# A change to a kernel

A Trainium2 kernel in raw Bass. Each change is traced through the code before it is run; then its result is given, and at the end why.

## The inputs

From the reference program:

~~~python
D_MODEL = 1024
BATCH = 1
SEQ = 256
DEPTH = 2
GRID_W = 64
CTX_LEN = 256
N_MIXERS = 4
Q_BLOCK = 128
ROPE_BASE = 10000.0
EPS = 1e-6
ADA_CHUNKS = 6
RET_HEADS = 4
RET_DK = D_MODEL // RET_HEADS
RET_DV = 2 * RET_DK
RET_CHUNK = 128
DIFF_HEADS = 8
DIFF_DH = D_MODEL // (2 * DIFF_HEADS)
DIFF_DV = 2 * DIFF_DH
NA_HEADS = 16
NA_DH = D_MODEL // NA_HEADS
NA_WIN_H = 8
NA_WIN_W = 16
MLA_HEADS = 16
MLA_Q_RANK = 256
MLA_KV_RANK = 128
MLA_NOPE = 64
MLA_ROPE = 32
MLA_V = 64
MLA_QK = MLA_NOPE + MLA_ROPE
FFN_HIDDEN = -(-8 * D_MODEL // (3 * 256)) * 256
N_MIXERS_2 = 2
D_FF = 4 * D_MODEL
CONV_WIDTH = 31
CONV_DIM = D_MODEL
MLSTM_INNER = 2 * D_MODEL
MLSTM_HEADS = 4
MLSTM_HEAD_DIM = MLSTM_INNER // MLSTM_HEADS
QKV_CONV_WIDTH = 5
CHUNK = 128
N_A = (DEPTH + 1) // 2
N_B = DEPTH // 2
ALPHA = (2 * DEPTH) ** 0.25
BETA = (8 * DEPTH) ** -0.25
LN_EPS = 1e-5
_drawn_inputs = setup_inputs
def setup_inputs(seed=0):
    out = dict(first_inputs(seed))
    for name, value in second_inputs(seed + 1).items():
        if name != "x":
            out[name + "_2"] = value
    return out
def setup_inputs(seed=0):
    import zlib
    import numpy as np
    out = dict(_drawn_inputs(seed))
    spreads = {}
    factors = {'ret_norm_g': 8.0,
     'diff_q_norm_g': 8.0,
     'diff_k_norm_g': 8.0,
     'diff_lambda': 8.0,
     'diff_subln_g': 24.052,
     'ada_b_2': 2.995,
     'conv_b_pw1_2': 8.0,
     'conv_b_dw_2': 8.0,
     'conv_ln_g_2': 35.719,
     'conv_ln_b_2': 41.824,
     'conv_b_pw2_2': 22.635,
     'ml_b_conv_2': 8.0,
     'ml_b_o_2': 26.115,
     'ml_gn_g_2': 28.546,
     'ml_skip_2': 28.586}
    for name, (base, spread) in spreads.items():
        noise = np.random.default_rng([zlib.crc32(name.encode()), seed]).standard_normal(out[name].shape)
        drawn = base * np.exp(spread * noise) if base else spread * noise
        out[name] = __import__('jax').numpy.asarray(drawn.astype(out[name].dtype))
    for name, factor in factors.items():
        out[name] = (out[name] * factor).astype(out[name].dtype)
    return out
~~~

## The kernel

This version passes the check below. Parts that the changes do not touch are left out, as marked.

~~~python
import math
from contextlib import ExitStack
import numpy as np
import concourse.bass as bass
from concourse import mybir
P = 128
D = 1024
LAT = 256
CTX = 256
TOK = LAT + CTX
DC = D // P
GRID_W = 64
RET_HEADS, RET_DK, RET_DV = 4, 256, 512
DIFF_HEADS, DIFF_DH, DIFF_DV = 8, 64, 128
# ... lines 15 to 17 left out
CONV_W, CONV_ROWS = 31, LAT // GRID_W
POOL_TAPS, TAP_RING = 11, 5
PE_TAPS = 5
DVE_TAPS = CONV_W - POOL_TAPS - PE_TAPS
# ... lines 22 to 34 left out
EPS, LN_EPS = 1e-6, 1e-5
ADA_TILES = 48
PHASES = [("ret_qk", 16), ("ret_v", 16), ("ret_g", 16), ("ret_out", 16), ("ffn0_in", 44), ("ffn0_out", 22),
# ... lines 38 to 42 left out
FIRST = {}
# ... lines 44 to 48 left out
COUNT = dict(PHASES)
# ... lines 50 to 60 left out
SLOTS = 4
LOOKAHEAD = SLOTS - 1
ADA_FIRST = 16
ADA_VECTOR = 11
VEC_LAYOUT = [("ret_norm_g", 16), ("diff_q_g", 1), ("diff_k_g", 1), ("subln_g", 1), ("ada_b", 4 * ADA_TILES),
# ... lines 66 to 72 stand in the diff
    VEC[_name] = _n
    _n += _count
N_VEC = _n
def program(nc, weights, ada, c_rows_d, x_t, ctx2_t, vecs_d, consts_d, ret_rope_d, ret_decay_d, diff_tab_d, lam_d,
# ... lines 77 to 82 left out
    MUL, ADD, SUB, MAX, MIN = ALU.mult, ALU.add, ALU.subtract, ALU.max, ALU.min
    ctx = ExitStack()
    with ctx:
        base = (nc.sbuf_base + 31) // 32 * 32
        def at(name, shape, offset, dt=F32):
            return nc.alloc_sbuf_tensor_at(name, shape, dt, offset=base + offset)
        K = 1024
# ... lines 90 to 92 left out
        X = at("x_res", [P, DC, TOK], 48 * K)
        H_AT, ARENA, TMP_AT, CONST_AT = 64 * K, 96 * K, 192 * K, 202 * K
        HHI = at("h_hi", [P, DC, TOK], H_AT, F32R)
        HLO = at("h_lo", [P, DC, TOK], H_AT + 16 * K, F32R)
        TMP = at("tmp", [P, 2560], TMP_AT)
        IDENT = at("ident", [P, P], CONST_AT)
        ONES = at("ones", [P, P], CONST_AT + 512)
        MOD = at("mod", [P, 4 * 2 * ADA_TILES], CONST_AT + 1024)
        VECS = at("vecs", [P, N_VEC], CONST_AT + 1024 + 1536)
        FUSE_AT = CONST_AT + 1024 + 1536 + 4 * (N_VEC + N_VEC % 8)
        FUSE = at("fuse", [P, 6 * DC], FUSE_AT)
        CELL = at("cell", [P, 2], FUSE_AT + 6 * DC * 4)
        assert base + FUSE_AT + 6 * DC * 4 + 8 <= nc.sbuf_usable_end
        def ada_area(name, offset):
            return (at(f"ada_junk_{name}", [P, 1024], offset), at(f"ada_ring_{name}", [P, 2, 1024], offset + 4 * K),
# ... lines 108 to 111 left out
        AREA_B, AREA_E, AREA_F = (ada_area("b", H_AT), ada_area("e", ARENA + 44 * K), ada_area("f", ARENA + 64 * K))
# ... lines 113 to 123 left out
        RSTAT = at("ret_stat", [P, 32], H_AT + 30 * K)
# ... lines 125 to 131 left out
        DQ = at("diff_q", [P, 8, LAT], ARENA)
        DK = at("diff_k", [P, 8, TOK], ARENA + 8 * K)
# ... lines 134 to 148 left out
        DCOL = at("diff_col", [P, 64], ARENA + 88 * K)
        CIN = at("conv_in", [P, 8, CONV_IN], ARENA)
        CTAP = at("conv_taps", [P, TAP_RING, CONV_OUT], ARENA + 20 * K)
        CACC = at("conv_acc", [P, 4, CONV_OUT], ARENA + 48 * K)
        CACCP = at("conv_acc_pool", [P, 2, CONV_OUT], ARENA + 58 * K)
        CZ = at("conv_z", [P, 8, TOK], ARENA + 32 * K)
# ... lines 155 to 193 left out
        PS = [ctx.enter_context(nc.psum_tensor(f"bank{i}", [P, 512], F32)) for i in range(8)]
        sems = {}
        def S(name):
            if name not in sems:
                sems[name] = ctx.enter_context(nc.semaphore(name))
            return sems[name]
        raw_full = [S(f"raw_full{s}") for s in range(SLOTS)]
        ada_full = [S(f"ada_full{s}") for s in range(2)]
        def vec(name, c=0, n=1):
            return VECS[:, VEC[name] + c:VEC[name] + c + n]
        def mod(layer, chunk, c, stream):
            a = layer * 2 * ADA_TILES + (chunk * DC + c) * 2 + stream
            return MOD[:, a:a + 1]
        STREAMS = ((0, slice(0, LAT)), (1, slice(LAT, TOK)))
        def streams(T):
            return STREAMS[:T // LAT]
        def tmp(i, n=512):
            return TMP[:, 512 * i:512 * i + n]
        def hbuf(c, n=512):
            return tmp((0, 1, 3, 4)[c % 4], n)
# ... lines 214 to 226 left out
        def bank_ready(eng, ph, o, group=0):
# ... lines 228 to 241 left out
        def _(sp):
# ... lines 243 to 253 left out
            def rows_and_ada(g, layer, area):
                first = 0 if layer < 2 else 2
# ... lines 256 to 288 left out
            sp.dma_start(x_spill, X[:, :, :]).then_inc(S("stored"), 16)
            sp.wait_ge(S("stored"), 32)
            sp.wait_ge(S("raw_done"), 2 * DC)
# ... lines 292 to 297 left out
            sp.dma_start(X[:, :, :], x_spill).then_inc(S("x_back"), 16)
# ... lines 299 to 315 left out
            sp.dma_start(out_d, X[:, :, 0:LAT]).then_inc(S("stored"), 16)
            sp.wait_ge(S("stored"), 48)
        @block.gpsimd
        def _(pool):
            pool.dma_start(VECS[:, :], vecs_d).then_inc(S("vecs_in"), 16)
            pool.dma_start(X[:, :, :], x_t).then_inc(S("x_in"), 16)
# ... lines 322 to 348 stand in the diff
                pool.wait_ge(S("dqk_rot"), u + 1)
# ... lines 350 to 352 left out
            for h in range(DIFF_HEADS):
# ... lines 354 to 365 stand in the diff
                acc = CACCP[:, p % 2, :]
                for j in range(1, POOL_TAPS):
                    n = POOL_TAPS * p + j
                    pool.wait_ge(S("tap_done"), n + 1)
                    first = CTAP[:, (n - 1) % TAP_RING, :] if j == 1 else acc
                    own(pool.tensor_tensor(acc, first, CTAP[:, n % TAP_RING, :], ADD))
            def relu_lo(j, T):
                for n in range(2):
                    def tile(t, i, s, done=16 * (2 * j + n)):
                        pool.wait_ge(S("m_sq_done"), t + (done + 1))
                        pool.wait_ge(S("m_hi_done"), t + (done + 1))
# ... lines 377 to 385 stand in the diff
            pool.wait_ge(S("z_spilled"), 16)
# ... lines 387 to 393 left out
            pool.wait_ge(S("tile_done"), FIRST["ml_k"] + COUNT["ml_k"])
# ... lines 395 to 409 left out
            for c in range(MLC):
# ... lines 411 to 417 stand in the diff
            mm = nc.tensor.matmul
# ... lines 419 to 424 left out
            def gemm_rows(ph, T, m, free, body=8, granted=0, upd0=None, before=None, after=None):
                g0, kinds = FIRST[ph], len(free)
                for name in free:
                    pe.sem_inc(S(name), 8 // kinds)
                def tile(t, i, s):
                    slot, bank = (g0 + s) % SLOTS, s % 8
                    pe.wait_ge(S("w_lo_done"), t + (g0 + 1))
# ... lines 432 to 438 left out
                for s in range(LOOKAHEAD):
                    pe.wait_ge(S("w_lo_done"), g0 + s + 1)
                    pe.wait_ge(S(free[s % kinds]), granted + s // kinds + 1)
                if upd0 is not None:
                    pe.wait_ge(S("x_upd"), upd0 + LOOKAHEAD)
                for k in range(DC):
                    pe.wait_ge(S("h_lo_done"), m * DC + k + 1)
# ... lines 446 to 465 left out
            def gemm_cols(ph, T, hi, lo, ready, ready_base, bank_left=None):
                g0, n = FIRST[ph], COUNT[ph]
                for k in range(n):
                    slot = (g0 + k) % SLOTS
                    pe.wait_ge(S("w_lo_done"), g0 + k + 1)
                    pe.wait_ge(S(ready), ready_base + k + 1)
# ... lines 472 to 479 left out
            def gemm_tokens(ph, group, n_k, hi, lo, n_t, bank0, first_wait):
                g0 = FIRST[ph] + group * n_k
                for k in range(n_k):
                    slot = (g0 + k) % SLOTS
                    pe.wait_ge(S("w_lo_done"), g0 + k + 1)
                    for t in range(n_t):
                        tok = slice(t * P, (t + 1) * P)
                        for half in range(2):
                            if k == 0:
                                first_wait(2 * t + half)
# ... lines 490 to 494 left out
            def square_sums(q, T, bank):
                for c in range(DC):
                    pe.wait_ge(S("sq_done"), q * DC + c + 1)
                    mm(PS[bank][:, 0:T], ONES[:, :], tmp(3 + c % 2, T), start=c == 0, stop=c == DC - 1)\
                        .then_inc(S("sq_used"), 1)
            def feature_sums(z, T, ready, ready_base, bank):
                for c in range(DC):
                    pe.wait_ge(S(ready), ready_base + c + 1)
# ... lines 503 to 507 left out
            for n in range(ADA_VECTOR, ADA_FIRST):
                pe.wait_ge(S(f"ada_first{n // 4}"), 16 * 4)
                col = 2 * (n - ADA_VECTOR)
                for k in range(DC):
# ... lines 512 to 518 stand in the diff
                    if grp == 0:
                        pe.wait_ge(S("qk_free"), 8 + 8 + b + 1)
                    elif b == 0:
                        pe.wait_ge(S("v_free"), 8)
                gemm_tokens("ret_v", grp, 8, HHI, HLO, 4, 0, rv_free)
# ... lines 524 to 558 left out
            gemm_cols("ret_out", TOK, YHI, YLO, "ret_y_lo_done", 0)
# ... lines 560 to 566 stand in the diff
                fhi, flo = (FHI, FLO) if layer == 0 else (FHI1, FLO1)
                gemm_cols(f"ffn{layer}_out", T, fhi, flo, "f_lo_done", FFN_C * layer)
# ... lines 569 to 575 stand in the diff
                    for a in range(LOOKAHEAD):
                        pe.wait_ge(S("w_lo_done"), g0 + a + 1)
                    for k in range(DC):
                        pe.wait_ge(S("h_lo_done"), 2 * DC + k + 1)
# ... lines 580 to 584 left out
                elif LOOKAHEAD <= t < 16:
                    T = TOK if t < 8 else LAT
                    slot = (g0 + t) % SLOTS
                    pe.wait_ge(S("w_lo_done"), g0 + t + 1)
# ... lines 589 to 605 left out
                if 0 <= u < 16:
# ... lines 607 to 609 left out
                    src = DK[:, u, 0:LAT] if u < 8 else DQ[:, u - 8, :]
                    mm(PS[6 + u % 2][:, 0:LAT], D_ROT, src, start=True, stop=True).then_inc(S("dqk_rot"), 1)
# ... lines 612 to 662 left out
            def conv_taps(t):
# ... lines 664 to 668 left out
                for out0, rows, in0, pitch, n in ((0, CONV_ROWS, 0, ROW_PADDED, GRID_W), (LAT, 1, CONV_CTX, CTX, CTX)):
                    for j in range(PE_TAPS):
                        first = in0 + DVE_TAPS + j
                        last = mm(PS[2 * p % 8][:, out0:out0 + rows * n], CDIAG[:, p % 2, j, :],
                                  CIN[:, p, first:first + rows * pitch].rearrange("p (r w) -> p r w", w=pitch)[:, :, 0:n],
                                  start=j == 0, stop=j == PE_TAPS - 1)
                last.then_inc(S("conv_pe_done"), 1)
            gemm_rows("pw1", TOK, 4, ["pw1_gate_free", "pw1_a_free"], 16, before=conv_bank_left, after=conv_taps)
# ... lines 677 to 688 stand in the diff
                    gemm_cols(f"mlp{j}{half}_out", T, MHI, MLO, "mlp_free", before + 8,
# ... lines 690 to 696 stand in the diff
            gemm_rows("up_z", LAT, 6, ["z_free"])
# ... lines 698 to 727 left out
            def gemm_inner(ph, grp, x_base, kdone):
                g0 = FIRST[ph] + 16 * grp
                for k in range(MLC):
                    slot = (g0 + k) % SLOTS
                    pe.wait_ge(S("w_lo_done"), g0 + k + 1)
# ... lines 733 to 828 left out
        def _(act):
            def f(out, in_, func, **kw):
                return nc.scalar.activation(out, in_, func, **kw)
            own = Chain(act, S("act_own"))
            def hi(n, slot, first=False):
                act.wait_ge(raw_full[slot], raw_full_value(n, slot))
                if not first:
                    act.wait_ge(S("tile_done"), n - LOOKAHEAD)
                f(WHI[:, slot, :], RAW[:, slot, :], ACT.Copy).then_inc(S("w_hi_done"), 1)
            def hi_ahead(ph, t, s):
                n0 = FIRST[ph] + LOOKAHEAD
# ... lines 840 to 858 stand in the diff
                act.wait_ge(S("ls_u"), q + 1)
# ... lines 860 to 862 left out
            f(vec("c_cols", 0, 2 * DC), vec("c_cols", 0, 2 * DC), ACT.Silu).then_inc(S("silu_c_done"), 1)
            f(C_ROWS[:, 0:2, :], C_ROWS[:, 0:2, :], ACT.Silu).then_inc(S("silu_c_done"), 1)
            act.wait_ge(S("x_in"), 16)
            for c in range(DC):
# ... lines 867 to 877 stand in the diff
                hi_ahead("ret_qk", t, t)
# ... lines 879 to 893 left out
            for h in range(RET_HEADS):
# ... lines 895 to 899 left out
                for t in range(4):
                    n = 4 * h + t
                    st = 16 * (t % 2)
                    act.wait_ge(S("ret_var"), n + 1)
                    f(RSTAT[:, st + 9:st + 10], RSTAT[:, st + 8:st + 9], ACT.Sqrt).then_inc(S("ret_std"), 1)
# ... lines 905 to 907 left out
                    f(ON[:, t % 2, :], PS[3 + t][:, :], ACT.Identity, scale=RSTAT[:, st + 10:st + 11],
                      bias=RSTAT[:, st + 11:st + 12]).then_inc(S("on_done"), 1)
            act.wait_ge(S("ret_y_done"), 16)
            for c in range(16):
                f(YHI[:, c, :], RG[:, c, :], ACT.Copy).then_inc(S("ret_y_hi_done"), 1)
# ... lines 913 to 919 stand in the diff
                    hi_ahead(ph, t, s)
                    p = i * 4 + s // 2
                    if s % 2 == 0:
                        act.wait_ge(S("tile_done"), t + (FIRST[ph] + 1))
                        act.wait_ge(S(f"ffn{layer}_g_free"), p + 3)
                        f(tmp(3 + s // 2 % 2, T), PS[s][:, 0:T], ACT.Silu).then_inc(S(f"ffn{layer}_a_free"), 1)
                    else:
                        act.wait_ge(S(f"ffn{layer}_g_free"), p + 5)
                        f(fhi[:, p, 0:T], tmp(s // 2 % 2, T), ACT.Copy).then_inc(S("f_hi_done"), 1)
                tiles(act, COUNT[ph], 8, tile)
# ... lines 930 to 936 stand in the diff
                    hi_ahead("diff_qk", t, t)
# ... lines 938 to 943 left out
                    f(DRAWB[:, t % 4, 0:T], PS[t % 4][:, 0:T], ACT.Copy).then_inc(S("dqk_raw"), 1)
                u = t - 1
                if 0 <= u < 16:
                    T = TOK if u < 8 else LAT
                    act.wait_ge(S("dqk_var"), u + 1)
                    f(DRST[:, u % 2, 0:T], DRST[:, u % 2, 0:T], ACT.Sqrt).then_inc(S("dqk_std"), 1)
            for k in range(8):
                hi_ahead("diff_v", k, k)
            for b in range(1, 8, 2):
                bank_ready(act, "diff_v", b)
                f(DV[:, b // 2, 512:1024], PS[b][:, :], ACT.Copy).then_inc(S("v_free"), 1)
            act.wait_ge(S("lam_dot"), 1)
            f(DCOL[:, 2:4], DCOL[:, 2:4], ACT.Exp).then_inc(S("lam_exp"), 1)
            scale = DIFF_DH ** -0.5
            for u in range(16 + 2):
                if u < 16:
                    for m in range(2):
# ... lines 961 to 964 left out
                        f(DE[:, u % 2, m, :], PS[2 * (u % 2) + m][:, :], ACT.Exp, scale=scale,
                          bias=DCOL[:, col:col + 1], accum_out=DCOL[:, col + 4:col + 5]).then_inc(S("d_exp"), 1)
                a = u - 2
                if 0 <= a < 16:
# ... lines 969 to 971 left out
                    f(DPT[:, a % 2, :], PS[4 + a % 2][:, :], ACT.Copy).then_inc(S("d_pt"), 1)
            for h in range(DIFF_HEADS + 1):
# ... lines 974 to 979 left out
                if 0 <= g:
                    act.wait_ge(S("do_var"), g + 1)
                    f(tmp(1 + g % 2, LAT), tmp(1 + g % 2, LAT), ACT.Sqrt).then_inc(S("do_std"), 1)
            for h in range(DIFF_HEADS):
                act.wait_ge(S("do_norm"), h + 1)
# ... lines 985 to 991 stand in the diff
                f(CZ[:, p, 0:LAT].rearrange("p (r w) -> p r w", w=GRID_W),
                  acc[:, 0:CONV_CTX].rearrange("p (r w) -> p r w", w=ROW_PADDED)[:, :, 0:GRID_W],
                  ACT.Identity, bias=vec("b_dw", p))
                f(CZ[:, p, LAT:TOK], acc[:, CONV_CTX:CONV_CTX + CTX], ACT.Identity, bias=vec("b_dw", p))\
# ... lines 996 to 1003 left out
            for t in range(16):
                p, bank = t // 2, t % 8
# ... lines 1006 to 1011 left out
                else:
                    act.wait_ge(S("pw1_a_free"), 4 + p + 1)
                    for j in range(POOL_TAPS):
# ... lines 1015 to 1019 left out
                        f(CTAP[:, n % TAP_RING, :], CIN[:, p, tap:tap + CONV_OUT], ACT.Copy,
                          scale=vec("w_dw", p * CONV_W + tap)).then_inc(S("tap_done"), 1)
                    if p + 1 < DC:
                        conv_diag(p + 1)
# ... lines 1024 to 1030 stand in the diff
                    act.wait_ge(S("cz_lo_done"), c - 1)
                own(f(tmp(c % 2), CZ[:, c, :], ACT.Silu, scale=vec("conv_ln_g", c), bias=vec("conv_ln_b", c)))
# ... lines 1033 to 1040 stand in the diff
                        hi_ahead(ph, t, s)
                        act.wait_ge(S("tile_done"), t + (FIRST[ph] + 1))
                        act.wait_ge(S("mlp_free"), t + (before + 7))
                        f(tmp(3 + s % 2, T), PS[s][:, 0:T], ACT.Relu).then_inc(S("m_relu_done"), 1)
                        act.wait_ge(S("m_relu_done"), t + (done + 1))
# ... lines 1046 to 1054 stand in the diff
                f(XMHI[:, t, :], PS[s][:, :], ACT.Copy).then_inc(S("up_hi_done"), 1)
            tiles(act, 16, 8, up_x)
            def up_z(t, i, s):
                hi_ahead("up_z", t, s)
                act.wait_ge(S("tile_done"), t + (FIRST["up_z"] + 1))
# ... lines 1060 to 1068 left out
            for c in range(MLC):
# ... lines 1070 to 1072 left out
                f(tmp(c % 2), PS[1 + c % 2][:, :], ACT.Copy).then_inc(S("vt_done"), 1)
# ... lines 1074 to 1079 left out
            for g in range(4):
# ... lines 1081 to 1085 left out
                for n in range(4):
                    t, half = n // 2, n % 2
# ... lines 1088 to 1091 left out
            for k in range(-2, 32):
                if k >= 0:
                    hi_ahead("ml_q", k, k)
                if k + 2 < MLC:
                    f(XMHI[:, k + 2, :], XC[:, k + 2, :], ACT.Copy).then_inc(S("xc_hi_done"), 1)
# ... lines 1097 to 1137 left out
            for h in range(ML_HEADS):
                z = MH[:, 0, 512 * h:512 * (h + 1)]
                f(z, z, ACT.Identity, scale=GN_RSTD[:, h:h + 1], bias=GN_NMR[:, h:h + 1]).then_inc(S("hn_done"), 1)
            for c in range(MLC):
                act.wait_ge(S("ml_y_raw"), c + 1)
                f(MYHI[:, c, :], tmp(c % 4, LAT), ACT.Copy).then_inc(S("ml_y_hi"), 1)
# ... lines 1144 to 1146 left out
        def _(dve):
            V = nc.vector
            own = Chain(dve, S("dve_own"))
            def lo(n, slot):
                dve.wait_ge(S("w_hi_done"), n + 1)
                V.tensor_tensor(WLO[:, slot, :], RAW[:, slot, :], WHI[:, slot, :].bitcast(F32), SUB)\
                    .then_inc(S("w_lo_done"), 1)
            def lo_ahead(ph, t, s):
                n0 = FIRST[ph] + LOOKAHEAD
                lo(t + n0, (n0 + s) % SLOTS)
# ... lines 1157 to 1162 left out
            def ada_tile(t, i, s, body, g0, area):
                dve.wait_ge(ada_full[s % 2], i * (8 * body) + 16 * ((g0 + s) // 2 + 1))
                if g0 or not isinstance(t, int) or t:
                    dve.wait_ge(S("ada_used"), t + g0)
                ada_product(t + (g0 + ADA_FIRST), area[1][:, s % 2, :], area).then_inc(S("ada_used"), 1)
# ... lines 1168 to 1176 left out
            def weights_only(ph, n_ada=0, g0=0, area=None):
                def both(t, i, s):
                    lo_ahead(ph, t, s)
# ... lines 1180 to 1201 stand in the diff
                for o in range(DC):
                    bank_ready(dve, ph, o)
                    for st, cols in streams(T):
                        last = V.scalar_tensor_tensor(X[:, o, cols], PS[o][:, cols], mod(layer, gate, o, st),
# ... lines 1206 to 1208 left out
            def layer_norm(ln, q, T, z):
                dve.wait_ge(S("ln_sum_done"), ln + 1)
                own(V.tensor_scalar(tmp(2, T), PS[0][:, 0:T], 1.0 / D, None, MUL))
# ... lines 1212 to 1218 stand in the diff
                V.tensor_scalar(u, e, 1.0, None, ADD).then_inc(S("ls_u"), 1)
                dve.wait_ge(S("ls_u"), q + 1)
                own(V.tensor_scalar(t1, u, -1.0, None, ADD))
                own(V.tensor_tensor(e, e, t1, SUB))
# ... lines 1223 to 1227 left out
                own(V.tensor_tensor(out, a, e, SUB))
            dve.wait_ge(S("silu_c_done"), 2)
            for n in range(ADA_VECTOR):
# ... lines 1231 to 1237 stand in the diff
            ada_finish(0, ADA_FIRST)
            dve.wait_ge(S("x_in"), 16)
            modulate(0, TOK, *mods(0, 0))
            dve.wait_ge(S("consts_in"), 48)
            for t in range(16):
                lo_ahead("ret_qk", t, t)
                rot = tmp(4)[:, t % 2 * LAT:(t % 2 + 1) * LAT]
                if t >= 2:
# ... lines 1246 to 1273 left out
            for h in range(RET_HEADS):
# ... lines 1275 to 1287 left out
                for t in range(4):
                    n, st = 4 * h + t, 16 * (t % 2)
# ... lines 1290 to 1298 left out
                    V.scalar_tensor_tensor(RSTAT[:, st + 11:st + 12], RSTAT[:, st + 6:st + 7], -1.0,
                                           RSTAT[:, st + 10:st + 11], MUL, MUL).then_inc(S("ret_nmr"), 1)
# ... lines 1301 to 1311 left out
            weights_only("ret_out", 16, 32, AREA_B)
            dve.wait_ge(S("ada_used"), 48)
# ... lines 1314 to 1320 stand in the diff
                def tile(t, i, s, t0=0):
                    lo_ahead(ph, t + t0, s + t0)
                    if layer == 0:
                        ada_tile(t, i, s, 8, 48 + t0, AREA_G)
                    if s % 2:
# ... lines 1326 to 1328 left out
                        dve.wait_ge(S(f"ffn{layer}_a_free"), p + 5)
                        V.tensor_tensor(raw, PS[s % 8][:, 0:T], tmp(3 + s // 2 % 2, T), MUL)\
                            .then_inc(S(f"ffn{layer}_g_free"), 1)
                        dve.wait_ge(S("f_hi_done"), p + (FFN_C * layer + 1))
                        V.tensor_tensor(flo[:, p, 0:T], raw, fhi[:, p, 0:T].bitcast(F32), SUB)\
                            .then_inc(S("f_lo_done"), 1)
                        dve.wait_ge(S("f_lo_done"), p + (FFN_C * layer + 1))
# ... lines 1336 to 1345 left out
                else:
                    tiles(dve, COUNT[ph], 8, tile)
                    rows_back(5)
                    weights_only("ffn1_out", 6, 114, AREA_E)
                    dve.wait_ge(S("ada_used"), 120)
# ... lines 1351 to 1357 stand in the diff
                    lo_ahead("diff_qk", t, t)
# ... lines 1359 to 1391 left out
            V.reduce_sum(DCOL[:, 3:4], DLAM[:, 128:192], AX.X).then_inc(S("lam_dot"), 1)
# ... lines 1393 to 1396 left out
            scale = DIFF_DH ** -0.5
# ... lines 1398 to 1487 left out
            for c in range(DC):
                V.tensor_tensor(CZ[:, c, :], CZ[:, c, :], tmp(2), MUL).then_inc(S("cz_norm"), 1)
            for c in range(DC):
                dve.wait_ge(S("cz_hi_done"), c + 1)
                V.tensor_tensor(HLO[:, c, :], tmp(c % 2), HHI[:, c, :].bitcast(F32), SUB).then_inc(S("cz_lo_done"), 1)
# ... lines 1493 to 1500 left out
            def norm_x(ln, q, T, g, b, j):
                layer_norm(ln, q, T, X)
                for c in range(DC):
                    last = V.tensor_tensor(X[:, c, 0:T], X[:, c, 0:T], tmp(2, T), MUL)
                own(last)
# ... lines 1506 to 1512 stand in the diff
                f_gain, f_bias = FUSE[:, 0:2 * DC], FUSE[:, 2 * DC:4 * DC]
                a_gain, a_bias = FUSE[:, 4 * DC:5 * DC], FUSE[:, 5 * DC:6 * DC]
                for st in range(2):
                    V.tensor_tensor(f_gain[:, st::2], sc[:, st::2], gain, MUL)
                    V.tensor_tensor(f_bias[:, st::2], sc[:, st::2], bias, MUL)
                V.tensor_scalar(a_gain, gain, ALPHA, None, MUL)
                own(V.tensor_scalar(a_bias, bias, ALPHA, None, MUL))
                own(V.tensor_tensor(f_bias, f_bias, sh, ADD))
# ... lines 1521 to 1536 stand in the diff
                        lo_ahead(ph, t, s)
                        if j == 0:
                            ada_tile(t, i, s, 8, 120 + 32 * n, AREA_F)
# ... lines 1540 to 1545 left out
                    tiles(dve, 16, 8, tile)
# ... lines 1547 to 1562 stand in the diff
            def up_x(t, i, s):
                lo_ahead("up_x", t, s)
# ... lines 1565 to 1571 stand in the diff
                for b in range(0, 8, 2):
# ... lines 1573 to 1791 left out
    return np.stack([a, b], axis=1).reshape(-1, P, 1024)
# ... lines 1793 to 1797 left out
def kernel(**inputs):
# ... lines 1799 to 1805 left out
    def mlp(j):
# ... lines 1807 to 1836 left out
    named = {
        "c_cols": np.stack([a["c"][0].reshape(DC, P).T, a["c_ctx"].reshape(DC, P).T], axis=2).reshape(P, 2 * DC),
        "ret_norm_g": _chunks(a["ret_norm_g"][0]),
        "diff_q_g": np.tile(a["diff_q_norm_g"][0], 2)[:, None],
        "diff_k_g": np.tile(a["diff_k_norm_g"][0], 2)[:, None],
# ... lines 1842 to 1852 left out
        "ln2_g": _chunks(a["ln2_g_2"].reshape(-1)), "ln2_b": _chunks(a["ln2_b_2"].reshape(-1)),
        "ml_b_conv": _chunks(a["ml_b_conv_2"][0]),
        "ml_w_conv": a["ml_w_conv_2"][0].T.reshape(MLC, P, ML_TAPS).transpose(1, 0, 2).reshape(P, -1),
        "gn_g": _chunks(a["ml_gn_g_2"][0]),
# ... lines 1857 to 1862 stand in the diff
    consts, ret_rope, ret_decay, diff_tab, sel = _constants()
    lam = np.broadcast_to(a["diff_lambda"][0].reshape(1, 256), (P, 256))
    b_o = np.broadcast_to(a["ml_b_o_2"][0].reshape(1, 4096), (P, 4096))
# ... lines 1866 to 1878 left out
~~~

## The check

Each version is built for the chip and then run in the instruction-level simulator with its race detector on. The run must end, and the outputs must be finite and agree with the reference within bounds. A version can fail by a data race, a semaphore race, a deadlock, NaN or inf, wrong values, a read of memory that it has not written, or a refusal by the build. The simulator fills memory that was never written with NaN and refuses most reads of bytes that still belong to an earlier tile. The race detector takes semaphore waits and drains, with what follows from them, as order. Queue order serves between TensorE's matmuls and transposes, except in the row-tile case below; on another engine it does not order a compute instruction's write after an earlier compute instruction's read, whatever the distance. It also counts as data races, when nothing orders them, two engines on one PSUM bank and 32-partition quadrant, reads included; two matmuls from different row tiles of one tiling mode into one bank and quadrant; and two Pool instructions in which different Q7 cores both read or both write the same 16 partitions, the cores being counted from each operand's start partition. A wait on an engine's compute instruction covers its earlier compute instructions. Most reads of SBUF or PSUM bytes last written under another tensor's name are refused, padding included.

## Change 1, to the kernel above

~~~diff
--- before.py
+++ after.py
@@ -66,7 +66,7 @@
               ("decay", 8), ("b_pw1", 16), ("w_dw", 8 * CONV_W), ("b_dw", 8), ("conv_ln_g", 8),
               ("conv_ln_b", 8), ("b_pw2", 8), ("ln1_g", 16), ("ln1_b", 16), ("ln2_g", 16), ("ln2_b", 16),
               ("ml_b_conv", 16), ("ml_w_conv", 16 * ML_TAPS), ("gn_g", 16), ("skip", 16), ("b_gate", 1), ("gate_sel", 2 * 36),
-              ("c_cols", 2 * DC)]
+              ("c_cols", 2 * DC), ("eps", 2)]
 VEC = {}
 _n = 0
 for _name, _count in VEC_LAYOUT:
@@ -322,27 +322,19 @@
             pool.dma_start(IDENT[:, :], consts_d[0]).then_inc(S("consts_in"), 16)
             pool.dma_start(ONES[:, :], consts_d[1]).then_inc(S("consts_in"), 16)
             pool.dma_start(ROPE[:, :, :, :], ret_rope_d).then_inc(S("consts_in"), 16)
-            def lo_split(m, T):
-                for c in range(DC):
-                    pool.wait_ge(S("h_hi_done"), m * DC + c + 1)
-                    pool.tensor_tensor(HLO[:, c, 0:T], hbuf(c, T), HHI[:, c, 0:T].bitcast(F32), SUB)\
-                        .then_inc(S("h_lo_done"), 1)
             for n in range(LOOKAHEAD):
                 pool.wait_ge(S("w_hi_done"), n + 1)
                 pool.tensor_tensor(WLO[:, n, :], RAW[:, n, :], WHI[:, n, :].bitcast(F32), SUB)\
                     .then_inc(S("w_lo_done"), 1)
-            lo_split(0, TOK)
             for t in range(16):
                 pool.wait_ge(S("qk_free"), 8 + t + 1)
                 pool.tensor_tensor(QK[:, t, 0:LAT], QK[:, t, 0:LAT], tmp(4)[:, t % 2 * LAT:(t % 2 + 1) * LAT], ADD)\
                     .then_inc(S("qk_rope_done"), 1)
             pool.wait_ge(S("tile_done"), FIRST["ret_g"] + COUNT["ret_g"])
             pool.dma_start(DECAY_E[:, :, :], ret_decay_d).then_inc(S("decay_in"), 16)
-            lo_split(1, TOK)
             pool.wait_ge(S("tile_done"), FIRST["ffn0_out"] + COUNT["ffn0_out"])
             pool.dma_start(DTAB[:, :], diff_tab_d).then_inc(S("diff_tab_in"), 16)
             pool.dma_start(DLAM[:, :], lam_d).then_inc(S("diff_tab_in"), 16)
-            lo_split(2, TOK)
             own = Chain(pool, S("pool_own"))
             for u in range(16):
                 dst = DK[:, u, 0:LAT] if u < 8 else DQ[:, u - 8, :]
@@ -354,12 +346,10 @@
                 pool.wait_ge(S("do_hi_done"), h + 1)
                 pool.tensor_tensor(DOLO[:, h, :], DO[:, h, :], DOHI[:, h, :].bitcast(F32), SUB)\
                     .then_inc(S("do_lo_done"), 1)
-            lo_split(3, LAT)
             pool.wait_ge(S("h_lo_done"), 3 * DC)
             pool.dma_start(X[:, :, LAT:TOK], ctx2_t).then_inc(S("x_in"), 16)
             pool.wait_ge(S("tile_done"), FIRST["ffn1_out"] + COUNT["ffn1_out"])
             own(pool.memset(CIN[:, :, :], 0.0))
-            lo_split(4, TOK)
             for p in range(DC):
                 if p >= 2:
                     pool.wait_ge(S("conv_acc_done"), p - 1)
@@ -377,9 +367,8 @@
                         pool.tensor_tensor(MLO[:, t, 0:T], tmp(s % 2, T), MHI[:, t, 0:T].bitcast(F32), SUB)\
                             .then_inc(S("mlp_free"), 1)
                     tiles(pool, 16, 8, tile)
-            lo_split(5, TOK)
             relu_lo(0, TOK)
-            lo_split(6, TOK)
+            pool.wait_ge(S("h_lo_done"), 7 * DC)
             pool.dma_start(X[:, 0:3, LAT:TOK], w_gate_d).then_inc(S("ml_tables_in"), 16)
             pool.wait_ge(S("z_free"), 8 + MLC)
             pool.dma_start(z_spill, MZ[:, :, :]).then_inc(S("z_spilled"), 16)
@@ -411,7 +400,6 @@
                 pool.wait_ge(S("ml_y_hi"), c + 1)
                 pool.tensor_tensor(MYLO[:, c, :], tmp(c % 4, LAT), MYHI[:, c, :].bitcast(F32), SUB)\
                     .then_inc(S("ml_y_lo"), 1)
-            lo_split(7, LAT)
             relu_lo(1, LAT)
         @block.tensor
         def _(pe):
@@ -512,7 +500,7 @@
                     last = mm(PS[7][:, col:col + 2], ADA_RAW[:, n, k * P:(k + 1) * P], vec("c_cols", 2 * k, 2),
                               start=k == 0, stop=k == DC - 1)
             last.then_inc(S("ada_pe_done"), 1)
-            pe.wait_ge(S("var_done"), 1)
+            pe.wait_ge(S("std_done"), 1)
             gemm_rows("ret_qk", TOK, 0, ["qk_free"], 16)
             for grp in range(2):
                 def rv_free(b, grp=grp):
@@ -560,7 +548,7 @@
             def ffn(layer, T, q, m, xbase, in_free):
                 pe.wait_ge(S("x_upd"), xbase - DC + 1)
                 square_sums(q, T, 0)
-                pe.wait_ge(S("var_done"), q + 1)
+                pe.wait_ge(S("std_done"), q + 1)
                 gemm_rows(f"ffn{layer}_in", T, m, in_free)
                 for name in in_free:
                     pe.wait_ge(S(name), 4 + 22)
@@ -569,7 +557,7 @@
             ffn(0, TOK, 1, 1, 8, ["ffn0_a_free", "ffn0_g_free"])
             pe.wait_ge(S("x_upd"), 16 - DC + 1)
             square_sums(2, TOK, 0)
-            pe.wait_ge(S("var_done"), 3)
+            pe.wait_ge(S("std_done"), 3)
             g0 = FIRST["diff_qk"]
             for t in range(16 + 3):
                 if t == 0:
@@ -677,12 +665,12 @@
             pe.wait_ge(S("pw1_a_free"), 4 + 8)
             feature_sums(CZ, TOK, "conv_z_done", 0, 0)
             square_sums(4, TOK, 1)
-            pe.wait_ge(S("var_done"), 5)
+            pe.wait_ge(S("std_done"), 5)
             gemm_cols("pw2", TOK, HHI, HLO, "cz_lo_done", 0)
             def mlp(j, T, q, m, xbase):
                 feature_sums(X, T, "x_upd", xbase, 0)
                 square_sums(q, T, 1)
-                pe.wait_ge(S("var_done"), q + 1)
+                pe.wait_ge(S("std_done"), q + 1)
                 for n, half in enumerate("ab"):
                     before = 24 * (2 * j + n)
                     gemm_rows(f"mlp{j}{half}_in", T, m, ["mlp_free"], granted=before, upd0=xbase + 8 if n else None)
@@ -690,7 +678,7 @@
                               ("m_relu_done", 16 * (2 * j + n) + 8))
                 feature_sums(X, T, "x_upd", xbase + 16, 0)
                 square_sums(q + 1, T, 1)
-                pe.wait_ge(S("var_done"), q + 2)
+                pe.wait_ge(S("std_done"), q + 2)
             mlp(0, TOK, 5, 5, 32 + 0)
             gemm_rows("up_x", TOK, 6, ["up_free"])
             pe.wait_ge(S("up_free"), 8 + 16)
@@ -840,19 +828,27 @@
                 hi(t + n0, (n0 + s) % SLOTS, first=isinstance(t, int) and t + n0 < SLOTS)
             def weights_only(ph):
                 tiles(act, COUNT[ph], SLOTS, lambda t, i, s: hi_ahead(ph, t, s))
-            def squares(q, T, z, ready, ready_base):
+            def std(q, T, bank, ln=0):
+                act.wait_ge(S("sq_used"), DC * (q + 1))
+                f(tmp(2, T), PS[bank][:, 0:T], ACT.Sqrt, scale=1.0 / D, bias=vec("eps", ln)).then_inc(S("std_done"), 1)
+            def squares(q, T, z, ready, ready_base, bank=0):
                 for c in range(DC):
                     act.wait_ge(S(ready), ready_base + c + 1)
                     if c >= 2:
                         act.wait_ge(S("sq_used"), q * DC + c - 1)
                     f(tmp(3 + c % 2, T), z[:, c, 0:T], ACT.Square).then_inc(S("sq_done"), 1)
                 f(CELL[:, 1:2], ONES[:, 0:1], ACT.Sqrt)
-                act.wait_ge(S("var_done"), q + 1)
-                f(tmp(2, T), tmp(2, T), ACT.Sqrt).then_inc(S("std_done"), 1)
-            def h_hi(m, T):
+                std(q, T, bank, bank)
+            def h_hi(m, T, shift):
                 for c in range(DC):
                     act.wait_ge(S("raw_done"), m * DC + c + 1)
-                    f(HHI[:, c, 0:T], hbuf(c, T), ACT.Copy).then_inc(S("h_hi_done"), 1)
+                    for st, cols in STREAMS[:T // LAT]:
+                        last = f(HHI[:, c, cols], hbuf(c)[:, cols], ACT.Identity, bias=shift(c, st))
+                    last.then_inc(S("h_hi_done"), 1)
+            def shifts(layer, first):
+                return lambda c, st: mod(layer, first, c, st)
+            def fused_shift(c, st):
+                return FUSE[:, 2 * DC + 2 * c + st:2 * DC + 2 * c + st + 1]
             def log_sigmoid(q, a, e, u, l):
                 act.wait_ge(S("ls_abs"), q + 1)
                 f(e, a, ACT.Exp, scale=-1.0).then_inc(S("ls_exp"), 1)
@@ -867,11 +863,10 @@
                 if c >= 2:
                     act.wait_ge(S("sq_used"), c - 1)
                 f(tmp(3 + c % 2), X[:, c, :], ACT.Square).then_inc(S("sq_done"), 1)
-            act.wait_ge(S("var_done"), 1)
-            f(tmp(2), tmp(2), ACT.Sqrt).then_inc(S("std_done"), 1)
+            std(0, TOK, 0)
             for n in range(LOOKAHEAD):
                 hi(n, n, first=True)
-            h_hi(0, TOK)
+            h_hi(0, TOK, shifts(0, 0))
             act.wait_ge(S("c_rows2_in"), 16)
             f(C_ROWS[:, 2:4, :], C_ROWS[:, 2:4, :], ACT.Silu).then_inc(S("silu_c_done"), 1)
             for t in range(16):
@@ -913,7 +908,7 @@
             weights_only("ret_out")
             def ffn(layer, T, q, m, x0):
                 squares(q, T, X, "x_upd", x0)
-                h_hi(m, T)
+                h_hi(m, T, shifts(layer, 3))
                 ph = f"ffn{layer}_in"
                 fhi = FHI if layer == 0 else FHI1
                 def tile(t, i, s):
@@ -930,7 +925,7 @@
                 weights_only(f"ffn{layer}_out")
             ffn(0, TOK, 1, 1, 0)
             squares(2, TOK, X, "x_upd", 8)
-            h_hi(2, TOK)
+            h_hi(2, TOK, shifts(1, 0))
             for t in range(16 + 3):
                 if t < 16:
                     T = TOK if t < 8 else LAT
@@ -985,7 +980,7 @@
                 f(DOHI[:, h, :], DO[:, h, :], ACT.Copy).then_inc(S("do_hi_done"), 1)
             weights_only("diff_out")
             ffn(1, LAT, 3, 3, 16)
-            h_hi(4, TOK)
+            h_hi(4, TOK, shifts(2, 0))
             def conv_z(p):
                 acc = CACC[:, 2 * (p % 2), :]
                 act.wait_ge(S("conv_acc_done"), p + 1)
@@ -1024,7 +1019,7 @@
                     if p:
                         conv_z(p - 1)
             conv_z(DC - 1)
-            squares(4, TOK, CZ, "z_centered", 0)
+            squares(4, TOK, CZ, "z_centered", 0, 1)
             for c in range(DC):
                 act.wait_ge(S("cz_norm"), c + 1)
                 if c >= 2:
@@ -1033,8 +1028,8 @@
                 f(HHI[:, c, :], tmp(c % 2), ACT.Copy).then_inc(S("cz_hi_done"), 1)
             weights_only("pw2")
             def mlp(j, T, q, m, ln):
-                squares(q, T, X, "z_centered", ln * DC)
-                h_hi(m, T)
+                squares(q, T, X, "z_centered", ln * DC, 1)
+                h_hi(m, T, fused_shift)
                 for n, half in enumerate("ab"):
                     ph, before, done = f"mlp{j}{half}_in", 24 * (2 * j + n), 16 * (2 * j + n)
                     def tile(t, i, s):
@@ -1046,9 +1041,9 @@
                         f(MHI[:, t, 0:T], tmp(3 + s % 2, T), ACT.Square).then_inc(S("m_hi_done"), 1)
                     tiles(act, 16, 8, tile)
                     weights_only(f"mlp{j}{half}_out")
-                squares(q + 1, T, X, "z_centered", (ln + 1) * DC)
+                squares(q + 1, T, X, "z_centered", (ln + 1) * DC, 1)
             mlp(0, TOK, 5, 5, 1)
-            h_hi(6, TOK)
+            h_hi(6, TOK, fused_shift)
             def up_x(t, i, s):
                 hi_ahead("up_x", t, s)
                 act.wait_ge(S("tile_done"), t + (FIRST["up_x"] + 1))
@@ -1180,22 +1175,28 @@
                     ada_tile(t, i, s, SLOTS, g0, area)
                 tiles(dve, n_ada, SLOTS, both)
                 tiles(dve, COUNT[ph] - n_ada, SLOTS, lambda t, i, s: lo_ahead(ph, t + n_ada, s + n_ada))
-            def variance(q, T, bank, eps):
-                dve.wait_ge(S("sq_used"), DC * (q + 1))
-                V.tensor_scalar(tmp(2, T), PS[bank][:, 0:T], 1.0 / D, eps, MUL, ADD).then_inc(S("var_done"), 1)
+            def inverse_std(q, T):
                 dve.wait_ge(S("std_done"), q + 1)
                 own(V.reciprocal(tmp(2, T), tmp(2, T)))
             def modulate(m, T, scale, shift, normed=True):
-                for c in range(DC):
-                    if c >= 4:
-                        dve.wait_ge(S("h_lo_done"), m * DC + c - 3)
-                    src = X[:, c, :]
-                    if normed:
-                        src = hbuf(c)
-                        own(V.tensor_tensor(hbuf(c, T), X[:, c, 0:T], tmp(2, T), MUL))
-                    for st, cols in streams(T):
-                        last = V.tensor_scalar(hbuf(c)[:, cols], src[:, cols], scale(c, st), shift(c, st), MUL, ADD)
-                    last.then_inc(S("raw_done"), 1)
+                for c in range(DC + 1):
+                    if c < DC:
+                        if c >= 4:
+                            dve.wait_ge(S("h_lo_done"), m * DC + c - 3)
+                        for st, cols in streams(T):
+                            if normed:
+                                last = V.scalar_tensor_tensor(hbuf(c)[:, cols], X[:, c, cols], scale(c, st),
+                                                              tmp(2)[:, cols], MUL, MUL)
+                            else:
+                                last = V.tensor_scalar(hbuf(c)[:, cols], X[:, c, cols], scale(c, st), None, MUL)
+                        last.then_inc(S("raw_done"), 1)
+                    g = c - 1
+                    if g >= 0:
+                        dve.wait_ge(S("h_hi_done"), m * DC + g + 1)
+                        for st, cols in streams(T):
+                            last = V.scalar_tensor_tensor(HLO[:, g, cols], hbuf(g)[:, cols], shift(g, st),
+                                                          HHI[:, g, cols].bitcast(F32), ADD, SUB)
+                        last.then_inc(S("h_lo_done"), 1)
             def mods(layer, first):
                 return (lambda c, st: mod(layer, first + 1, c, st)), (lambda c, st: mod(layer, first, c, st))
             def residual(ph, T, layer, gate, x0):
@@ -1212,7 +1213,7 @@
                 for c in range(DC):
                     V.tensor_tensor(z[:, c, 0:T], z[:, c, 0:T], tmp(2, T), SUB).then_inc(S("z_centered"), 1)
                 dve.wait_ge(S("z_centered"), DC * (ln + 1))
-                variance(q, T, 1, LN_EPS)
+                inverse_std(q, T)
             def log_sigmoid(q, x, a, e, u, l, t1, out):
                 V.scalar_tensor_tensor(a, x, -1.0, x, MUL, MAX).then_inc(S("ls_abs"), 1)
                 dve.wait_ge(S("ls_exp"), q + 1)
@@ -1231,7 +1232,7 @@
                 dve.wait_ge(S(f"ada_first{n // 4}"), 16 * 4)
                 own(ada_product(n, ADA_RAW[:, n, :], AREA_A))
                 if n == 7:
-                    variance(0, TOK, 0, EPS)
+                    inverse_std(0, TOK)
             dve.wait_ge(S("ada_pe_done"), 1)
             own(V.tensor_copy(MOD[:, 2 * ADA_VECTOR:2 * ADA_FIRST], PS[7][:, 0:2 * (ADA_FIRST - ADA_VECTOR)]))
             dve.wait_ge(S("vecs_in"), 16)
@@ -1314,7 +1315,7 @@
             ada_finish(48, 64)
             residual("ret_out", TOK, 0, 2, 0)
             def ffn(layer, T, q, m, x0):
-                variance(q, T, 0, EPS)
+                inverse_std(q, T)
                 modulate(m, T, *mods(layer, 3))
                 ph = f"ffn{layer}_in"
                 fhi, flo = (FHI, FLO) if layer == 0 else (FHI1, FLO1)
@@ -1351,7 +1352,7 @@
                     ada_finish(128, 136)
                 residual(f"ffn{layer}_out", T, layer, 5, x0)
             ffn(0, TOK, 1, 1, 8)
-            variance(2, TOK, 0, EPS)
+            inverse_std(2, TOK)
             modulate(2, TOK, *mods(1, 0))
             for t in range(16 + 3):
                 if t < 16:
@@ -1506,7 +1507,7 @@
                 for c in range(DC):
                     V.tensor_scalar(X[:, c, 0:T], X[:, c, 0:T], vec(g, 8 * j + c), vec(b, 8 * j + c), MUL, ADD)\
                         .then_inc(S("x_final"), 1)
-            def norm_modulate(ln, q, m, T, g, b, j, layer, first, keep):
+            def norm_modulate(ln, q, m, T, g, b, j, layer, first):
                 a = layer * 2 * ADA_TILES
                 sc, sh = (MOD[:, a + 2 * DC * k:a + 2 * DC * (k + 1)] for k in (first + 1, first))
                 gain, bias = vec(g, 8 * j, DC), vec(b, 8 * j, DC)
@@ -1521,16 +1522,20 @@
                 layer_norm(ln, q, T, X)
                 modulate(m, T, lambda c, st: f_gain[:, 2 * c + st:2 * c + st + 1],
                          lambda c, st: f_bias[:, 2 * c + st:2 * c + st + 1])
-                for c in range(DC):
-                    last = V.tensor_tensor(X[:, c, 0:keep], X[:, c, 0:keep], tmp(2, keep), MUL)
-                own(last)
-                for c in range(DC):
-                    last = V.tensor_scalar(X[:, c, 0:keep], X[:, c, 0:keep], a_gain[:, c:c + 1], a_bias[:, c:c + 1],
-                                           MUL, ADD)
-                own(last)
+            def keep_x(c, T):
+                own(V.tensor_tensor(X[:, c, 0:T], X[:, c, 0:T], tmp(2, T), MUL))
+                a_gain, a_bias = FUSE[:, 4 * DC:5 * DC], FUSE[:, 5 * DC:6 * DC]
+                own(V.tensor_scalar(X[:, c, 0:T], X[:, c, 0:T], a_gain[:, c:c + 1], a_bias[:, c:c + 1], MUL, ADD))
+            def weights_and_keep(ph, T, n_ada=0, g0=0, area=None):
+                for t in range(COUNT[ph]):
+                    lo_ahead(ph, t, t)
+                    if t < n_ada:
+                        ada_tile(t, 0, t, SLOTS, g0, area)
+                    if 4 <= t < 4 + DC:
+                        keep_x(t - 4, T)
             def mlp(j, T, q, m, ln, x0):
                 layer = 2 + j
-                norm_modulate(ln, q, m, T, "ln1_g", "ln1_b", j, layer, 3, T)
+                norm_modulate(ln, q, m, T, "ln1_g", "ln1_b", j, layer, 3)
                 for n, half in enumerate("ab"):
                     ph, before, done = f"mlp{j}{half}_in", 24 * (2 * j + n), 16 * (2 * j + n)
                     def tile(t, i, s):
@@ -1547,16 +1552,18 @@
                     if j == 0 and n == 0:
                         dve.wait_ge(S("ada_used"), 136)
                         ada_finish(136, 144)
-                        weights_only("mlp0a_out", 16, 136, AREA_F)
+                        weights_and_keep("mlp0a_out", T, 16, 136, AREA_F)
                     elif j == 0:
                         weights_only("mlp0b_out", 8, 168, AREA_F)
                         dve.wait_ge(S("ada_used"), 176)
                         ada_finish(144, 192)
+                    elif n == 0:
+                        weights_and_keep("mlp1a_out", T)
                     else:
-                        weights_only(f"mlp{j}{half}_out")
+                        weights_only("mlp1b_out")
                     residual(f"mlp{j}{half}_out", T, layer, 5, x0 + 8 * n)
                 if j == 0:
-                    norm_modulate(ln + 1, q + 1, 6, T, "ln2_g", "ln2_b", j, 3, 0, LAT)
+                    norm_modulate(ln + 1, q + 1, 6, T, "ln2_g", "ln2_b", j, 3, 0)
                 else:
                     norm_x(ln + 1, q + 1, T, "ln2_g", "ln2_b", j)
             mlp(0, TOK, 5, 5, 1, 40)
@@ -1565,7 +1572,7 @@
                 dve.wait_ge(S("up_hi_done"), t + 1)
                 V.tensor_tensor(XMLO[:, t, :], PS[s][:, :], XMHI[:, t, :].bitcast(F32), SUB).then_inc(S("up_free"), 1)
             tiles(dve, 16, 8, up_x)
-            weights_only("up_z")
+            weights_and_keep("up_z", LAT)
             for grp in range(2):
                 for k in range(16):
                     lo_ahead("ml_v", 16 * grp + k, 16 * grp + k)
@@ -1857,6 +1864,7 @@
         "skip": _chunks(a["ml_skip_2"][0]),
         "b_gate": b_gate,
         "gate_sel": gate_sel,
+        "eps": np.broadcast_to(np.array([[EPS, LN_EPS]], f32), (P, 2)),
     }
     vecs = np.concatenate([named[name] for name, _ in VEC_LAYOUT], axis=1)
     assert vecs.shape == (P, N_VEC)
~~~

### Trace

**1. Diff, hunk by hunk.**
- VEC_LAYOUT gains `("eps", 2)`, so VECS, FUSE_AT and CELL move. `named` supplies EPS and LN_EPS.
- Pool: every `lo_split` goes (HLO writes, `h_lo_done` increments). One `h_lo_done >= 7*DC` wait is added before the w_gate DMA.
- PE: every `var_done` wait becomes a `std_done` wait.
- ACT: new `std` (PS[bank] into TMP slot 2). `squares` takes a bank. `h_hi` now adds the shift from MOD or FUSE.
- DVE: `variance` becomes `inverse_std`. `modulate` makes the scaled value in hbuf and, one chunk later, HLO, incrementing `h_lo_done`.
- DVE: the rescale of X moves to `keep_x`, run inside `weights_and_keep` for mlp0a_out, mlp1a_out and up_z.

**2. Does the space assert still hold?** The layout sums, with ML_TAPS = 5 as in QKV_CONV_WIDTH, to 211 + 8+16+248+8+8 = 499, then 579 after ln2_b, 780 after gate_sel and 796 after c_cols. It is 798 with eps. The padded size was 4*(796+4) = 3200 bytes and is now 4*(798+6) = 3216. The end moves from 206848+2560+3200+192+8 = 212808 to 212824. The Trainium skill gives 224 - 16 = 208 KiB = 212992 usable. `base` is a multiple of 32; the old end allowed at most 184, the new one at most 168, so both allow up to 160. Nothing changes for any legal base.

**3. Is `eps` right and written?** `std(q, T, bank, bank)` picks column 0 (EPS) for bank 0 and column 1 (LN_EPS) for bank 1. `squares(4, ..., 1)` and the mlp calls pass 1, matching `square_sums(4, TOK, 1)` and `square_sums(q, T, 1)`. The columns arrive with the same `vecs_d` DMA as c_cols, which ACT already uses before `std(0, TOK, 0)`; the wait for that stands in left-out lines. ACT's in-place Silu covers only the 16 c_cols columns.

**4. Does ACT's `std` collide on PSUM or TMP slot 2?** It waits `sq_used >= 8*(q+1)`, so the last matmul into the bank is complete. PE's next write into banks 0 and 1 follows `std_done >= q+1`; for q = 0 the ada matmuls go to PS[7]. For the layer norms, ACT has waited all eight `z_centered`, which come after DVE's reads of TMP slot 2 and of PS[0]. For the ffn norms it has waited eight `x_upd`. DVE reads TMP slot 2 only after `dve.wait_ge(S("std_done"), q + 1)`. Closed.

**5. Is `modulate` sound inside?** Take m = 0.
- c = 0: DVE writes hbuf(0), `raw_done` 1.
- c = 1: writes hbuf(1), waits `h_hi_done` 1, writes HLO[0], `h_lo_done` 1.
- c = 4: waits `h_lo_done >= 1`, met by HLO[0]; hbuf(4) is TMP slot 0 again, and both readers of hbuf(0) are done.
- c = 7: waits 4. c = 8: only HLO[7], `h_lo_done` 8.

ACT's `h_hi` waits `raw_done` c+1 and nothing later, so there is no cycle. hbuf(g) read back on DVE is ordered through ACT's `h_hi_done`. In value, ACT computes hbuf + shift with one fp32 rounding (the Trainium skill, ScalarE page: the affine is a fused multiply-add), and DVE computes (hbuf + shift) - HHI. The pair is a correct split. FUSE column 2*DC+2c+st is `f_bias[2c+st]`.

**6. Does `keep_x` find its operands intact?** The printed mlp lines use TMP slots 0, 1, 3 and 4. The DVE tile body and ACT's up_z body are partly left out, so slot 2 there is not visible. FUSE is rewritten only by the next `norm_modulate`. t = 4..11 covers chunks 0..7, before `residual`. For up_z, T = LAT leaves columns LAT:TOK to the w_gate DMA, which waits for all of m = 6's `h_lo_done`. In `ada_tile(t, 0, t, SLOTS, ...)` the wait 16*((136+t)//2+1) equals the looped form's i*32 + 16*((136+s)//2+1). Nothing printed breaks it.

**7. What went with the removed Pool blocks?** `lo_split(0)` stood right after Pool's first three weight splits, each ending `.then_inc(S("w_lo_done"), 1)` for n = 0, 1, 2. The later increments of the same semaphore come from DVE: `lo_ahead("ret_qk", t, t)` at t = 0 is `lo(3, 3)`. Question: what puts DVE's increment after Pool's three?

Before the change, DVE's `modulate(0)` at c = 4 waited `h_lo_done >= 1`, an increment of Pool's `lo_split(0)`. A wait on an engine's compute instruction covers its earlier compute instructions, so Pool's three `w_lo_done` increments preceded everything DVE did afterwards.

**8. And after the change?** The same line `dve.wait_ge(S("h_lo_done"), m * DC + c - 3)` is now met by DVE's own increments. Walking DVE up to `lo(3, 3)`:
- `silu_c_done` is from ACT, and `ada_first` from DMA.
- `std_done` is from ACT, and `ada_pe_done` from PE, whose printed waits there are on DMA and ACT.
- `vecs_in`, `x_in` and `consts_in` are DMA completions issued on Pool's queue before the splits, so they do not cover the splits.
- `h_hi_done` is from ACT. ACT's `h_hi(0)` waits `raw_done`, and its `hi(n, n, first=True)` waits only `raw_full`.
- `lo(3, 3)` waits `w_hi_done >= 4`. ACT reaches it through `hi_ahead` at t = 0, where 0 + 3 < SLOTS makes `first` true, so there is no `tile_done` wait.

No edge from Pool's splits reaches DVE. DVE's increment is unordered with all three of Pool's.

**9. Who is hurt?** PE in `gemm_rows("ret_qk", ...)` does `pe.wait_ge(S("w_lo_done"), g0 + s + 1)` for s = 0, 1, 2, waiting for 1, 2, 3. The value 3 can be two from Pool plus one from DVE's slot 3, with WLO[2] not yet written. PE's wait for `h_lo_done` up to 8 used to cover the splits as well; those increments are now DVE's. Different increments can meet the wait, and the reads of WLO slots 0..2 lose their certain writer. Only n = 3 is exposed: `lo(4)` needs `hi(4)`, which waits `tile_done >= 1`.

**10. Other orders that leaned on Pool.** Pool's rope add still waits `qk_free`. The ctx2 DMA waits `h_lo_done >= 3*DC`, now from DVE after modulate(2), whose raw stage has read X. SP's `raw_done >= 2*DC` still marks the end of the X reads. No second counter raised by both Pool and DVE shows in the printed lines.

**11. Weighing.** Space, PSUM banks, hbuf reuse and the arithmetic close. The missing edge from Pool to DVE on `w_lo_done` exists on every schedule and sits at the first weight gemm, ahead of any other candidate. In real timing Pool is probably long done, so values would likely be right, but an order-based detector should object. Its nature is a wait that different increments can meet; the data race on WLO is its consequence. The forecast is a semaphore race on `w_lo_done` at ret_qk.

Verdict before the run: it fails with a semaphore race (chance of passing: 6 in 100).

### Result

The version was refused by the build.

~~~text
AssertionError: SBUF tensor fuse_60 offset=229136 not aligned to 32
  line 1883, in kernel: program(nc, *args, out)
  line 103, in program: FUSE = at("fuse", [P, 6 * DC], FUSE_AT)
  line 88, in at: return nc.alloc_sbuf_tensor_at(name, shape, dt, offset=base + offset)
~~~

## Trying a fix

The message rejects FUSE at 229136. CONST_AT plus 2560 is 209408; the two `eps` columns make N_VEC 798. `4 * (N_VEC + N_VEC % 8)` adds the remainder 6, giving 3216 and FUSE_AT 212624; hence base is 16512. The old 796 worked because its remainder, 4, was also its padding. `-N_VEC % 8` supplies 2: 3200 bytes and offset 229120, a multiple of 32. CELL, 192 later, is aligned too. Mending the formula fixes later counts as well. An order lost with `lo_split` is also mended: steps 7 to 9 show Pool's first `w_lo_done` increments; a second is lost only if the CIN memset reached its writers through nothing but Pool's `h_lo_done` for m = 4. DVE is to wait for the three splits and, as a precaution, ACT's `h_hi(4, ...)` for the memset.

~~~diff
--- before.py
+++ after.py
@@ -100,5 +100,5 @@
         MOD = at("mod", [P, 4 * 2 * ADA_TILES], CONST_AT + 1024)
         VECS = at("vecs", [P, N_VEC], CONST_AT + 1024 + 1536)
-        FUSE_AT = CONST_AT + 1024 + 1536 + 4 * (N_VEC + N_VEC % 8)
+        FUSE_AT = CONST_AT + 1024 + 1536 + 4 * (N_VEC + -N_VEC % 8)
         FUSE = at("fuse", [P, 6 * DC], FUSE_AT)
         CELL = at("cell", [P, 2], FUSE_AT + 6 * DC * 4)
@@ -351,4 +351,5 @@
             pool.wait_ge(S("tile_done"), FIRST["ffn1_out"] + COUNT["ffn1_out"])
             own(pool.memset(CIN[:, :, :], 0.0))
+            pool.sem_inc(S("cin_zeroed"), 1)
             for p in range(DC):
                 if p >= 2:
@@ -981,4 +982,5 @@
             weights_only("diff_out")
             ffn(1, LAT, 3, 3, 16)
+            act.wait_ge(S("cin_zeroed"), 1)
             h_hi(4, TOK, shifts(2, 0))
             def conv_z(p):
@@ -1241,4 +1243,5 @@
             modulate(0, TOK, *mods(0, 0))
             dve.wait_ge(S("consts_in"), 48)
+            dve.wait_ge(S("w_lo_done"), LOOKAHEAD)
             for t in range(16):
                 lo_ahead("ret_qk", t, t)
~~~

FUSE lands at 229120 and CELL ends at 229320, the old end. DVE's `lo(3, 3)` now follows all three Pool splits, which need only ACT's early `hi`, so no cycle arises. The CIN signal follows `own`, likely a completion wait, and passes through `h_hi_done` and `h_lo_done` to PE. Pool's memset needs no later ACT work. The remaining risk is TMP slot 2 or another Pool order in left-out lines. Chance of passing: 77 in 100.

The patched version passed the check.

The run confirms that the patched version builds and passes; it was not run on a chip. Rounding with `-N_VEC % 8` cures the refusal. The `cin_zeroed` pair was not tested alone. The wait supplies the order that steps 7 to 9 miss and gives up any overlap of `lo(3, 3)` with Pool's splits. The pair guesses at left-out lines and may add more order than needed.

## Why change 1 failed

The rule comes from the message: the builder refuses an SBUF tensor placed as `at` places it here, if its offset is not a multiple of 32. `N_VEC + N_VEC % 8` reaches a multiple of 8 only for remainders 0 and 4, so the kernel before the change was protected by its count and not by the formula. Every other term of FUSE's offset is a multiple of 32, which leaves the padded table size to decide the case.

On a chip. The build refuses this version, so no program exists and nothing reaches a chip.

The trace in hindsight. Step 2 went wrong. It computed 3216 and closed with "Nothing changes for any legal base", having tested only the end of the space. The printed code allowed the other test: `base` is rounded by `// 32 * 32`, and 3216 / 32 is 100.5. Step 1 has a smaller slip: VECS does not move, since its offset `CONST_AT + 1024 + 1536` does not depend on N_VEC. It only grows, and FUSE and CELL move.

Step 2 also held base plus the end against 212992, allowing a base of up to 160. The message implies 16512, so the 16 KiB reserve likely lies below the tensors. That slip did not cause the failure.

Step 11 repeats that space closes and ranks the race first, although a build refusal comes before any race.

The race of steps 7 to 9 on `w_lo_done` follows from the printed lines, provided that no left-out line, such as the body of `ada_finish` or a wait of SP, supplies the order; no run showed it. In the patched version `dve.wait_ge(S("w_lo_done"), LOOKAHEAD)` holds DVE's increment behind Pool's three.

Step 10 passes over `own(pool.memset(CIN[:, :, :], 0.0))`. The removed `lo_split(4, TOK)` stood after it, so Pool's `h_lo_done` increments for m = 4 carried the memset's order to PE. Whether a left-out line orders the writers of CIN otherwise is not visible.

To carry over. When a change lengthens a table whose size sets the offset of the next hand-placed SBUF tensor, recompute that offset modulo 32 as well as the end of the space. Test the padding formula on the new remainder: `n + n % 8` rounds up to a multiple of 8 only for remainders 0 and 4.
